# A change to a kernel

A Trainium2 kernel in raw Bass. Each change is traced through the code before it is run; then its result is given, and at the end why.

## The inputs

From the reference program:

~~~python
D_MODEL = 1024
BATCH = 1
SEQ = 1024
DEPTH = 1
DEC_BATCH = 8
DEC_SEQ = 4
PAST_LEN = 8192
PAGE_SIZE = 128
GROUP_DIM = 64
W_A = 6 * GROUP_DIM
W_B = 4 * GROUP_DIM
W_C = 6 * GROUP_DIM
D_MIX = W_A + W_B + W_C
D_IN = 2 * W_A + W_B + 3 * W_C
CONV_A_WIDTH = 31
CONV_A_HIST = CONV_A_WIDTH - 1
POOL_WINDOWS = (2, 4, 8, 16)
POOL_GROUP = W_B // len(POOL_WINDOWS)
POOL_HIST = max(POOL_WINDOWS) - 1
CONV_C_WIDTH = 3
CONV_C_HIST = CONV_C_WIDTH - 1
N_EXPERT_GROUPS = 4
EXPERTS_PER_GROUP = 4
N_EXPERTS = N_EXPERT_GROUPS * EXPERTS_PER_GROUP
TOP_K = 2
D_EXPERT = 512
LN_EPS = 1e-5
DEEPNORM_ALPHA = (2 * DEPTH) ** 0.25
DEEPNORM_BETA = (8 * DEPTH) ** -0.25
kernel_name = 'hybrid_conv_pool_shortconv_hiermoe_step'
_drawn_inputs = setup_inputs
def setup_inputs(seed: int = 0) -> dict:
    key = jax.random.key(seed)
    ks = jax.random.split(key, 32)
    f = jnp.float32
    nrm = lambda k, shape, s: jax.random.normal(k, shape, f) * s
    L = DEPTH
    return {
        'x_prompt': nrm(ks[0], (BATCH, SEQ, D_MODEL), 1.0),
        'x_sample': nrm(ks[1], (DEC_BATCH, DEC_SEQ, D_MODEL), 1.0),
        'state_conv_a': nrm(ks[2], (L, DEC_BATCH, CONV_A_HIST, W_A), 0.5),
        'state_pool_b': nrm(ks[3], (L, DEC_BATCH, POOL_HIST, W_B), 1.0),
        'state_conv_c': nrm(ks[4], (L, DEC_BATCH, CONV_C_HIST, W_C), 0.5),
        'w_in': nrm(ks[5], (L, D_MODEL, D_IN), D_MODEL ** -0.5),
        'b_in': nrm(ks[6], (L, D_IN), 0.02),
        'conv_a_w': nrm(ks[7], (L, CONV_A_WIDTH, W_A), CONV_A_WIDTH ** -0.5),
        'conv_a_b': nrm(ks[8], (L, W_A), 0.02),
        'ln_a_g': 1.0 + nrm(ks[9], (L, W_A), 0.02),
        'ln_a_b': nrm(ks[10], (L, W_A), 0.02),
        'w_pool': nrm(ks[11], (L, len(POOL_WINDOWS), POOL_GROUP, POOL_GROUP), POOL_GROUP ** -0.5),
        'pool_scale': 1.0 + nrm(ks[12], (L, W_B), 0.1),
        'conv_c_w': nrm(ks[13], (L, CONV_C_WIDTH, W_C), CONV_C_WIDTH ** -0.5),
        'w_out': nrm(ks[14], (L, D_MIX, D_MODEL), DEEPNORM_BETA * D_MIX ** -0.5),
        'b_out': nrm(ks[15], (L, D_MODEL), 0.02),
        'ln1_g': 1.0 + nrm(ks[16], (L, D_MODEL), 0.02),
        'ln1_b': nrm(ks[17], (L, D_MODEL), 0.02),
        'w_router_group': nrm(ks[18], (L, D_MODEL, N_EXPERT_GROUPS), D_MODEL ** -0.5),
        'b_router_group': nrm(ks[19], (L, N_EXPERT_GROUPS), 0.01),
        'w_router_expert': nrm(ks[20], (L, D_MODEL, N_EXPERTS), D_MODEL ** -0.5),
        'b_router_expert': nrm(ks[21], (L, N_EXPERTS), 0.01),
        'w_gate': nrm(ks[22], (L, N_EXPERTS, D_MODEL, D_EXPERT), D_MODEL ** -0.5),
        'w_up': nrm(ks[23], (L, N_EXPERTS, D_MODEL, D_EXPERT), D_MODEL ** -0.5),
        'w_down': nrm(ks[24], (L, N_EXPERTS, D_EXPERT, D_MODEL), DEEPNORM_BETA * D_EXPERT ** -0.5),
        'ln2_g': 1.0 + nrm(ks[25], (L, D_MODEL), 0.02),
        'ln2_b': nrm(ks[26], (L, D_MODEL), 0.02),
    }
def setup_inputs(seed=0):
    import zlib
    import numpy as np
    out = dict(_drawn_inputs(seed))
    spreads = {}
    factors = {'conv_a_b': 4.577,
     'ln_a_g': 20.035,
     'ln_a_b': 41.254,
     'b_out': 11.719,
     'b_router_group': 22.072,
     'b_router_expert': 20.41,
     'ln2_g': 21.992,
     'ln2_b': 21.958,
     'pool_scale': 3.786,
     'state_conv_c': 2.714}
    for name, (base, spread) in spreads.items():
        noise = np.random.default_rng([zlib.crc32(name.encode()), seed]).standard_normal(out[name].shape)
        drawn = base * np.exp(spread * noise) if base else spread * noise
        out[name] = __import__('jax').numpy.asarray(drawn.astype(out[name].dtype))
    for name, factor in factors.items():
        out[name] = (out[name] * factor).astype(out[name].dtype)
    return out
~~~

## The kernel

This version passes the check below. Parts that the changes do not touch are left out, as marked.

~~~python
from contextlib import ExitStack
import concourse.bass as bass
from concourse import mybir
F32 = mybir.dt.float32
F32R = mybir.dt.float32r
BF16 = mybir.dt.bfloat16
I32 = mybir.dt.int32
U32 = mybir.dt.uint32
ALU = mybir.AluOpType
ACT = mybir.ActivationFunctionType
AX = mybir.AxisListType.X
ds = bass.ds
P = 128
D = 1024
SEQ, DECB, DECT = 1024, 8, 4
NS = DECB * DECT
TOK = SEQ + NS
KD = D // P
NT = (TOK + P - 1) // P
GRP = TOK // 3
LASTP = SEQ - 2 * GRP
WA, WB, WC = 384, 256, 384
CA, CB, CC = WA // P, WB // P, WC // P
D_IN = 2 * WA + WB + 3 * WC
NCH = D_IN // P
TAPS, HA = 31, 30
HB = 15
HC = 2
NG, EPG = 4, 4
NE = NG * EPG
F = 512
KF = F // P
# ... lines 33 to 39 stand in the diff
         + [b for c in range(CC) for b in (BLK_CG + c, BLK_H + c)] + [BLK_BG + c for c in range(CC)])
LA, LAS = HA + SEQ, HA + DECT
EXTA = CA * (LA + DECB * LAS)
LB, LBS = HB + SEQ, HB + DECT
LC, LCS = HC + SEQ, HC + DECT
OFF_B = 2 * 2 * D
OFF_C = OFF_B + CB * (LB + DECB * LBS)
OFF_STAGE = OFF_C + CC * (LC + DECB * LCS)
OFF_BC = 4 * 2 * D
RAWW = OFF_BC + 3 * D
class Tally:
    def __init__(self, sem):
        self.sem, self.n = sem, 0
    def __call__(self, ins, by=1):
        ins.then_inc(self.sem, by)
        self.n = self.n + by
        return self.n
def build(nc, x_prompt, x_sample, st_a, st_b, st_c, w_in, b_in, conv_a_w, conv_a_b, ln_a_g, ln_a_b,
          w_pool, pool_scale, conv_c_w, w_out, b_out, ln1_g, ln1_b, w_rg, b_rg, w_re, b_re,
# ... lines 59 to 64 stand in the diff
        def sb(name, shape, dt):
            return ctx.enter_context(nc.sbuf_tensor(name, shape, dt))
        sems = {}
        def S(name):
            if name not in sems:
                sems[name] = ctx.enter_context(nc.semaphore(name))
            return sems[name]
        BIG = sb("BIG", [P, 2 * KD * TOK], F32R)
        WD = sb("WD", [P, 2 * KF * D], F32R)
        TH = sb("TH", [P, 3 * D], F32R)
        RAW = sb("RAW", [P, RAWW], F32)
        MIX = sb("MIX", [P, KD * TOK], F32)
        F2 = sb("F2", [P, 4 * TOK], F32)
        C = sb("C", [P, 912], F32)
        TRI = sb("TRI", [P, 2, P], BF16)
        NTI = sb("NTI", [P, 2 * NE + 1], I32)
# ... lines 81 to 90 left out
        wrt = const(KD * (NG + NE))
        brt = const(NG + NE)
        winv, wmin, tpos, rcnt = const(CB), const(CB), const(HB + 1), const(CB * (HB + 1))
        epsc, zc = const(1), const(1)
        def pcol(block):
            return pcB[:, block:block + 1] if isinstance(block, int) else pcB[:, ds(block, 1)]
        COL_CB, COL_G, COL_B, COL_PS, COL_CW = NCH, NCH + 3, NCH + 6, NCH + 9, NCH + 11
        xT = BIG[:, :].rearrange("p (s k t) -> p s k t", s=2, k=KD)
        wo = (BIG[:, :].rearrange("p (s x) -> p s x", s=2)[:, :, 0:KD * D].rearrange("p s (k n) -> p s k n", k=KD))
        win = WD[:, 0:4 * D].rearrange("p (q s k m) -> p q s k m", q=2, s=2, k=KD)
        mhl = WD[:, 4 * D:8 * D].rearrange("p (q s k m) -> p q s k m", q=2, s=2, k=KD)
        wd = WD[:, :].rearrange("p (s k n) -> p s k n", s=2, k=KF)
        xe = TH[:, 0:2 * D].rearrange("p (s k m) -> p s k m", s=2, k=KD)
        he = TH[:, 2 * D:3 * D].rearrange("p (s k m) -> p s k m", s=2, k=KF)
# ... lines 105 to 112 left out
        unit = [RAW[:, u * 2 * D:(u + 1) * 2 * D] if u < 4 else MIX[:, (u - 4) * 2 * D:(u - 3) * 2 * D]
                for u in range(6)]
        bc_g1, bc_b1, bc_bo = (RAW[:, OFF_BC + i * D:OFF_BC + (i + 1) * D] for i in range(3))
        mix = MIX[:, :].rearrange("p (c t) -> p c t", c=KD)
        gs = F2[:, 0:TOK]
        xrow = ([F2[:, 0:D], F2[:, TOK:TOK + D]] + [MIX[:, (2 + i) * D:(3 + i) * D] for i in range(NT - 3)]
                + [RAW[:, OFF_STAGE:OFF_STAGE + D]])
        wraw = [F2[:, 2 * TOK:2 * TOK + D], F2[:, 2 * TOK + D:2 * TOK + 2 * D]]
        trow = [F2[:, i * TOK:i * TOK + D] for i in range(3)]
        x1T = F2[:, 3 * TOK:3 * TOK + D].rearrange("p (k m) -> p k m", k=KD)
        moff = [4 * D]
# ... lines 124 to 128 left out
        def bank(b, n=512, rows=P):
            return PS[0:rows, b, 0:n]
# ... lines 131 to 140 left out
        it = mx(NTAB)
# ... lines 142 to 146 left out
        OHB = mx(2 * NT * NE).rearrange("p (k i e) -> p k i e", k=2, i=NT)
        OH1, OH2 = (OHB[:, k].rearrange("p i (g j) -> p i g j", g=NG) for k in range(2))
        prod = mx(NT * NE).rearrange("p (i g j) -> p i g j", i=NT, g=NG)
        Mb = mx(NT * NE // 2).bitcast(BF16).rearrange("p (i e) -> p i e", i=NT)
        ntf, inc, exc, ci, ci2 = (mx(NE) for _ in range(5))
# ... lines 152 to 155 left out
        oht = RAW[:, OFF_BC + NT * P:OFF_BC + NT * (P + 2 * NTAB)].bitcast(BF16
                  ).rearrange("p (k i h m) -> p k i h m", k=2, i=NT, h=2)
        ohe = RAW[:, OFF_BC + NT * (P + 2 * NTAB):OFF_BC + NT * (P + 4 * NTAB)
                  ].rearrange("p (k i m) -> p k i m", k=2, i=NT)
        tabf = mx(2 * NTAB)
        table = mx(NTAB).bitcast(U32)
        idxc = mx(1).bitcast(U32)
        diag = mx(4 * P).rearrange("p (q c m) -> p q c m", q=2, c=2)
        carrier = mx(4)
        xg, yrow, hid = F2[:, 0:D], F2[:, TOK:TOK + D], F2[:, 2 * TOK:2 * TOK + F]
        x1c = [RAW[:, i * D:(i + 1) * D] for i in range(8)] + [RAW[:, OFF_BC:OFF_BC + D]]
        bc_g2, bc_b2 = RAW[:, OFF_BC + D:OFF_BC + 2 * D], RAW[:, OFF_BC + 2 * D:OFF_BC + 3 * D]
        yg = [MIX[:, i * D:(i + 1) * D] for i in range(4)] + [F2[:, i * TOK:i * TOK + D] for i in range(4)]
# ... lines 169 to 191 left out
        def misc_ready(eng, name):
            eng.wait_ge(S("misc_done"), job_no[name] + 1)
        def taps(eng, c, n, w_of, bias, P_, S_, out, sem, base):
            for j in range(n):
                parts = [(out[:, ds(c, 1), h * 512:(h + 1) * 512],
                          P_[:, ds(c, 1), j + h * 512:j + (h + 1) * 512]) for h in range(2)]
                parts.append((out[:, ds(c, 1), SEQ:].rearrange("p a (b t) -> p (a b) t", b=DECB),
                              S_[:, ds(c, 1), :, j:j + DECT].rearrange("p a b t -> p (a b) t")))
                for h, (o, a) in enumerate(parts):
                    if j == 0 and bias is not None:
                        ins = eng.tensor_scalar(o, a, w_of(j), bias, ALU.mult, ALU.add)
                    elif j == 0:
                        ins = eng.tensor_scalar(o, a, w_of(j), None, ALU.mult)
                    else:
                        eng.wait_ge(sem, base + 3 * (j - 1) + h + 1)
# ... lines 207 to 231 stand in the diff
            eng.wait_ge(S("counts_ready"), 3)
            def one(e, splits):
                first, last = first_last(eng, e)
                with eng.If(first < last):
                    with eng.Fori(first, last) as t:
                        tile(t, e, False)
                tile(last, e, splits)
            with eng.Fori(0, NE - 1) as e:
                one(e, True)
            one(NE - 1, False)
        def load_unit(sp, e, u):
# ... lines 243 to 252 stand in the diff
            eng.wait_ge(S("mix_hi"), i + 1)
            eng.tensor_tensor(mhl[:, i % 2, 1, :, 0:M], mix[:, :, i * P:i * P + M],
                               mhl[:, i % 2, 0, :, 0:M].bitcast(F32), ALU.subtract).then_inc(S("mix_lo"), 1)
        def wo_lo(eng, u):
            eng.wait_ge(S("wo_hi"), u + 1)
            eng.tensor_tensor(unit_parts(u)[1], unit_raw(u), unit_parts(u)[0].bitcast(F32), ALU.subtract
                              ).then_inc(S("wo_lo"), 1)
        block = ctx.enter_context(nc.Block())
        @block.sync
        def _(sp):
            def load_x(i):
                sp.dma_start(xrow[i][0:rows_of(i)], xs if i == NT - 1 else xp[i * P:(i + 1) * P, :]
                             ).then_inc(S(f"x_rows{i}"), 16)
            def load_w(n, q, block_):
                src = w_in[0, :, ds(block_ * P, P)].rearrange("(k p) m -> p k m", p=P)
                sp.dma_start(wraw[q].rearrange("p (k m) -> p k m", k=KD), src).then_inc(S(f"win_raw{q}"), 16)
# ... lines 269 to 275 left out
            for src in (b_in, conv_a_b, ln_a_g, ln_a_b, pool_scale):
                n = src.shape[1] // P
                sp.dma_start(vec_rows[at:at + n, 1, :], src[0].rearrange("(c p) -> c p", p=P)
# ... lines 279 to 291 left out
            with sp.Fori(1, CA) as c:
                win_pair(2 * c, BLK_VAL + c, BLK_GATE + c)
            win_pair(N_U, BLK_U, BLK_U + 1)
            with sp.Fori(0, CC) as c:
# ... lines 296 to 303 left out
            def load_wo(u):
                sp.dma_start(unit_raw(u), w_out[0, u * 2 * P:(u + 1) * 2 * P, :].rearrange("(k p) n -> p k n", p=P)
# ... lines 306 to 329 left out
            for dst, src in ((bc_bo, b_out), (bc_g1, ln1_g), (bc_b1, ln1_b)):
                sp.dma_start(dst, src[0:1, :].to_broadcast((P, D))).then_inc(S("ln1_rows"), 16)
# ... lines 332 to 343 left out
                    sp.wait_ge(S("x1_turned"), i + 1)
                    load_t(i + 3)
                if i == 0:
                    for u in range(4):
                        sp.wait_ge(S("wo_lo"), u + 1)
                        load_unit(sp, 0, u)
            sp.wait_ge(S("mix_lo"), NT)
            for u in (4, 5):
                load_unit(sp, 0, u)
            def load_expert(e):
                for u in range(6):
                    wait_lo(sp, e - 1, u)
                    load_unit(sp, e, u)
# ... lines 357 to 367 stand in the diff
                M = rows_of(i)
                sp.dma_start(x1c[i][0:M], x1_dram[i * P:i * P + M, :]).then_inc(S(f"x1_back{i}"), 16)
            sp.dma_start(bc_g2, ln2_g[0:1, :].to_broadcast((P, D))).then_inc(S("ln2_rows"), 16)
            sp.dma_start(bc_b2, ln2_b[0:1, :].to_broadcast((P, D))).then_inc(S("ln2_rows"), 16)
            for i in range(NT):
                sp.wait_ge(S("out_ready"), i + 1)
                sp.dma_start(ys if i == NT - 1 else yp[i * P:(i + 1) * P, :], x1c[i][0:rows_of(i)]
                             ).then_inc(S("stored"), 16)
            sp.wait_ge(S("stored"), 16 * NT)
        @block.gpsimd
        def _(pool):
            own = Tally(S("pool_setup"))
            def then(ins):
# ... lines 381 to 385 left out
            own(pool.memset(epsc, EPS))
# ... lines 387 to 394 left out
            def win_lo(n, q):
                pool.wait_ge(S("win_hi"), n + 1)
                pool.tensor_tensor(win[:, q, 1], wraw[q].rearrange("p (k m) -> p k m", k=KD),
                                   win[:, q, 0].bitcast(F32), ALU.subtract).then_inc(S("win_lo"), 1)
            def gate_mul(m, n, P_, S_, c, hist):
                pool.wait_ge(S("projected"), n)
                pool.wait_ge(S("history_in"), 4)
                p_, s_ = P_[:, ds(c, 1), hist:hist + SEQ], S_[:, ds(c, 1), :, hist:hist + DECT]
# ... lines 403 to 414 left out
            pool.dma_start(wrt.rearrange("p (k c) -> p k c", k=KD)[:, :, NG:NG + NE],
                           w_re[0].rearrange("(k p) c -> p k c", p=P)).then_inc(S("router_in"), 16)
            pool.dma_start(brt[:, 0:NG], b_rg[0:1, :].to_broadcast((P, NG))).then_inc(S("router_in"), 16)
            pool.dma_start(brt[:, NG:], b_re[0:1, :].to_broadcast((P, NE))).then_inc(S("router_in"), 16)
            with pool.Fori(0, CA) as c:
# ... lines 420 to 424 left out
            def window_sum(c, i):
# ... lines 426 to 430 left out
                sums(pool.tensor_tensor(t[i % 2][:, lo:LB], a[:, lo:LB], a[:, lo - step:LB - step], ALU.add))
                sums(pool.tensor_tensor(u[i % 2][:, :, lo:LBS], b[:, :, lo:LBS], b[:, :, lo - step:LBS - step],
                                        ALU.add))
            def minus_token(c):
# ... lines 435 to 444 left out
                pool.tensor_tensor(m[:, 0:SEQ], m[:, 0:SEQ], bP[:, c, HB:], ALU.subtract).then_inc(S("pooled"), 1)
                ms = m[:, SEQ:].rearrange("p (b t) -> p b t", b=DECB)
                pool.tensor_tensor(ms, ms, bS[:, c, :, HB:], ALU.subtract).then_inc(S("pooled"), 1)
            def short_conv(c):
                o, p1, p2 = prods[c]
                pool.wait_ge(S("tap_products"), c + 1)
                pool.tensor_tensor(o, o, p1, ALU.add).then_inc(S("short_conv"), 1)
                pool.wait_ge(S("short_conv"), 2 * c + 1)
                pool.tensor_tensor(o, o, p2, ALU.add).then_inc(S("short_conv"), 1)
# ... lines 454 to 483 left out
            own2 = Tally(S("route_consts"))
            for i in range(NT - 1):
                M = rows_of(i)
                r = trow[(i + 2) % 3][0:M]
                if i + 2 < NT:
                    mix_lo(pool, i + 2)
                else:
                    pool.wait_ge(S("mix_lo"), NT)
                    for dst, n, base, step, mult in ((ig, P, 0, 1, 0), (it, NTAB, 0, 1, 0), (tokid[:, 0:NT], NT, 0, P, 0),
                                                     (tokid[:, NT:], 1, 0, 0, 1), (dsc, EPG, EPG, -1, 0)):
                        own2(pool.iota(dst, [[step, n]], base=base, channel_multiplier=mult,
                                       allow_small_or_imprecise_dtypes=True))
                pool.wait_ge(S("x1_normed"), i + 1)
# ... lines 497 to 536 stand in the diff
                M = rows_of(i)
                if i >= 4 + DVE_WEIGHS:
                    pool.wait_ge(S("y_summed"), i - 4 - DVE_WEIGHS + 1)
                elif i >= 4:
                    pool.wait_ge(S("out_weighed"), i - 4 + 1)
                for c in range(2):
                    pool.indirect_dma_start(yg[2 * (i % 4) + c][0:M], None, y_dram,
                                            bass.IndirectOffsetOnAxis(ap=slot[0:M, c, i:i + 1], axis=0)
                                            ).then_inc(S(f"y_back{i % 4}"), 16)
            for i in range(4):
                gather_y(i)
            pool.wait_ge(S("ln2_rows"), 32)
            for i in range(NT - 1):
                M = rows_of(i)
# ... lines 551 to 553 left out
                if i in POOL_SCALES:
                    pool.wait_ge(S("out_normed"), i + 1)
                    pool.tensor_tensor(x1c[i][0:M], x1c[i][0:M], bc_g2[0:M], ALU.mult).then_inc(S("out_scaled_pool"), 1)
                    pool.wait_ge(S("out_scaled_pool"), POOL_SCALES.index(i) + 1)
                else:
                    pool.wait_ge(S("out_scaled"), DVE_SCALES.index(i) + 1)
                pool.tensor_tensor(x1c[i][0:M], x1c[i][0:M], bc_b2[0:M], ALU.add).then_inc(S("out_ready"), 1)
        @block.scalar
        def _(act):
            def win_hi(n, q):
                act.wait_ge(S(f"win_raw{q}"), 16 * ((n - q) // 2 + 1) if isinstance(n, int) else (n - q) * 8 + 16)
                act.activation(win[:, q, 0], wraw[q].rearrange("p (k m) -> p k m", k=KD), ACT.Copy
                               ).then_inc(S("win_hi"), 1)
            win_hi(0, 0)
            def x_hi(i, q, M):
                act.wait_ge(S("x_turned"), i + 1)
                for h in range(2):
                    act.activation(xT[:, 0, 4 * h:4 * h + 4, ds(i * P, M)],
                                   bank(2 * q + h).rearrange("p (k m) -> p k m", k=4)[:, :, 0:M], ACT.Copy
                                   ).then_inc(S("x_hi"), 1)
            with act.Fori(0, 2) as i:
# ... lines 575 to 586 left out
            def to_ext(n, q, col_, P_, S_, c, hist, func=ACT.Identity):
                evacuate(n, q, col_, func,
                         lambda a, m: P_[:, ds(c, 1), hist + a:hist + a + m].rearrange("p a t -> p (a t)"),
                         S_[:, ds(c, 1), :, hist:hist + DECT].rearrange("p a b t -> p (a b) t"))
# ... lines 591 to 602 left out
            with act.Fori(1, CA) as c:
# ... lines 604 to 607 left out
            def window_scale(c):
                act.wait_ge(S("window_sums"), 4 if c == 0 else 12)
                m = mix[:, CA + c]
                for h in range(2):
                    r = slice(64 * h, 64 * h + 64)
                    w = winv[r, c:c + 1]
                    act.activation(m[r, HB + 1:SEQ], wsum_p[h][r, 2 * HB + 1:LB], ACT.Copy, scale=w)
                    mm = act.activation(m[r, SEQ:].rearrange("p (b t) -> p b t", b=DECB), wsum_s[h][r, :, HB:],
                                        ACT.Copy, scale=w)
                mm.then_inc(S("window_scaled"), 1)
            def tap_products(c):
# ... lines 619 to 621 left out
                for j in range(3):
                    w = pcol(COL_CW + j * CC + c)
                    act.activation(prods[c][j][:, 0:SEQ], cP[:, c, j:j + SEQ], ACT.Copy, scale=w)
                    mm = act.activation(prods[c][j][:, SEQ:].rearrange("p (b t) -> p b t", b=DECB),
                                        cS[:, c, :, j:j + DECT], ACT.Copy, scale=w)
# ... lines 627 to 640 left out
            def state_out(name, dst, rows, n, sem):
                misc_ready(act, name)
                act.activation(dst[0:rows], bank(MB[name], n, rows), ACT.Copy).then_inc(S(sem), 1)
# ... lines 644 to 647 left out
            for name, h, dst, rows in (("b01", 0, out_b[:, 0, :], nb0 * LBS), ("b01", 1, out_b[:, 1, :], (DECB - nb0) * LBS),
                                       ("b2", 0, out_b[:, 2, :], HB)):
                act.activation(dst[0:rows], bank(MB[name], 512, rows)[:, h * WB:(h + 1) * WB], ACT.Copy
                               ).then_inc(S("state_out_bc"), 1)
            state_out("a3", out_ap, HA, WA, "state_out_bc")
            for c in range(CB):
                for g in range(3):
                    misc_ready(act, f"p{c}{g}")
                    act.activation(mix[:, CA + c, g * GRP:(g + 1) * GRP], bank(MB[f"p{c}{g}"], GRP), ACT.Copy,
# ... lines 657 to 669 left out
            def deviation(g):
                misc_ready(act, f"v{g}")
                act.activation(stdev[g], bank(MB[f"v{g}"], GRP), ACT.Sqrt, bias=epsc, scale=1.0 / WA
# ... lines 673 to 686 left out
            def wo_hi(u):
                act.wait_ge(S("xT_used" if u < 3 else "multiplied"), u + 1 if u < 3 else NCH)
                act.wait_ge(S(f"wo_raw{u}"), 16)
                act.activation(unit_parts(u)[0], unit_raw(u), ACT.Copy).then_inc(S("wo_hi"), 1)
            def mix_hi(i):
                M = rows_of(i)
                act.activation(mhl[:, i % 2, 0, :, 0:M], mix[:, :, i * P:i * P + M], ACT.Copy).then_inc(S("mix_hi"), 1)
# ... lines 694 to 698 left out
            act.wait_ge(S("swished"), 3 * CA)
            act.wait_ge(S("pool_out"), 6)
            act.wait_ge(S("short_done"), 3 * CC)
            mix_hi(0)
            wo_hi(2)
            wo_hi(3)
            mix_hi(1)
            def turn_copy(i):
                M = rows_of(i)
                act.wait_ge(S("x1_turned"), i + 1)
                act.wait_ge(S("routed"), i)
                act.activation(x1T[:, :, 0:M], PS[:, 4:6, :].rearrange("p b (k m) -> p (b k) m", k=4)[:, :, 0:M],
                               ACT.Copy).then_inc(S("x1T_ready"), 1)
# ... lines 712 to 718 stand in the diff
                    act.wait_ge(S("out_multiplied"), i + 1)
                    mix_hi(i + 2)
                if i == NT - 1:
                    act.wait_ge(S("out_multiplied"), NT)
                    hi_unit(0, 0)
                act.wait_ge(S("stats1"), i + 1)
                act.activation(sd[i % 2][0:M], mv[i % 2][0:M, 1:2], ACT.Sqrt, bias=epsc[0:M]).then_inc(S("stdev1"), 1)
                if i == NT - 1:
                    turn_copy(i - 1)
                act.wait_ge(S("norm1"), 2 * (i + 1))
                r = trow[(i + 2) % 3][0:M]
                act.activation(r, r, ACT.Identity, bias=nmr[i % 2][0:M], scale=rstd[i % 2][0:M]
                               ).then_inc(S("x1_normed"), 1)
# ... lines 732 to 743 left out
            def xe_hi(t):
                act.wait_ge(S("xe_turned"), t + 1)
                act.activation(xe[:, 0], PS[:, 2:4, :].rearrange("p b (k m) -> p (b k) m", k=4), ACT.Copy
                               ).then_inc(S("xe_hi"), 1)
            for h, sem in enumerate(("half_turned", "xe_turned")):
                act.wait_ge(S(sem), 1)
                act.activation(xe[:, 0, 4 * h:4 * h + 4], bank(2 + h).rearrange("p (k m) -> p k m", k=4), ACT.Copy
                               ).then_inc(S("half_hi" if h == 0 else "xe_hi"), 1)
            def tile(t, e, last):
                act.wait_ge(S("first_half"), t + 1)
                act.activation(hid[:, 0:256], bank(0)[:, 0:256], ACT.Silu).then_inc(S("silu_done"), 1)
                act.wait_ge(S("hid_turned"), 2 * t + 1)
                act.activation(he[:, 0, 0:2, :], bank(4)[:, 0:256].rearrange("p (k m) -> p k m", k=2), ACT.Copy
                               ).then_inc(S("he_hi"), 1)
                if last:
                    for u in (0, 1):
                        act.wait_ge(S("unit_used"), 6 * t + u + 1)
                        hi_unit(e + 1, u)
                act.wait_ge(S("unit_used"), 6 * t + 4)
                act.activation(hid[:, 256:512], bank(1)[:, 0:256], ACT.Silu).then_inc(S("silu_done"), 1)
                xe_hi(t + 1)
                act.wait_ge(S("hid_turned"), 2 * t + 2)
                act.activation(he[:, 0, 2:4, :], bank(4)[:, 256:512].rearrange("p (k m) -> p k m", k=2), ACT.Copy
                               ).then_inc(S("he_hi"), 1)
                if last:
# ... lines 769 to 775 stand in the diff
                        hi_unit(e + 1, u)
            expert_tiles(act, tile)
            def diagonals(i):
                for c in range(2):
                    act.activation(diag[:, i % 2, c], ident, ACT.Copy, scale=wgt[:, c, i:i + 1]
                                   ).then_inc(S("diag_made"), 1)
            diagonals(DVE_WEIGHS)
            diagonals(DVE_WEIGHS + 1)
            for i in range(NT):
                M = rows_of(i)
                act.wait_ge(S(f"x1_back{i}"), 16)
                act.activation(x1c[i][0:M], x1c[i][0:M], ACT.Copy, scale=ALPHA).then_inc(S("x1_alpha"), 1)
            for i in range(NT):
# ... lines 789 to 793 left out
                act.activation(sd[i % 2][0:M], mv[i % 2][0:M, 1:2], ACT.Sqrt, bias=epsc[0:M]).then_inc(S("stdev2"), 1)
# ... lines 795 to 798 left out
        def _(dve):
# ... lines 800 to 811 left out
            def x_lo(i, q, M):
                for h in range(2):
                    dve.wait_ge(S("x_hi"), 2 * i + h + 1)
                    dve.tensor_tensor(xT[:, 1, 4 * h:4 * h + 4, ds(i * P, M)],
                                      bank(2 * q + h).rearrange("p (k m) -> p k m", k=4)[:, :, 0:M],
                                      xT[:, 0, 4 * h:4 * h + 4, ds(i * P, M)].bitcast(F32), ALU.subtract
                                      ).then_inc(S("x_lo"), 1)
            with dve.Fori(0, 2) as i:
# ... lines 820 to 834 left out
            def conv_a(c):
                dve.wait_ge(S("gate_mul"), 2 * (c + 1))
                taps(dve, c, TAPS, lambda j: pcA[:, ds(j * CA + c, 1)], pcol(COL_CB + c), aP, aS, mix,
                     S("conv_taps"), 3 * TAPS * c)
            with dve.Fori(0, CA) as c:
                conv_a(c)
            for g in range(3):
                misc_ready(dve, f"m{g}")
                for c in range(CA):
                    m = mix[:, c, g * GRP:(g + 1) * GRP]
                    dve.scalar_tensor_tensor(m, bank(MB[f"m{g}"], GRP), -1.0 / WA, m, ALU.mult, ALU.add
# ... lines 846 to 853 left out
            def short_mul(c):
                dve.wait_ge(S("multiplied"), N_BG + c + 1)
                dve.wait_ge(S("short_conv"), 2 * (c + 1))
                for g in range(3):
                    m = mix[:, 5 + c, g * GRP:(g + 1) * GRP]
                    dve.scalar_tensor_tensor(m, bank(3 * (c % 2) + g, GRP), pcol(BLK_BG + c), m, ALU.add, ALU.mult
# ... lines 860 to 885 left out
            def logits(i):
                M = rows_of(i)
                dve.wait_ge(S("routed"), i + 1)
                dve.tensor_tensor(L[0:M, i, :], bank(6, NG + NE, M), brt[0:M], ALU.add).then_inc(S("logits"), 1)
            for i in range(NT):
# ... lines 891 to 893 left out
                dve.scalar_tensor_tensor(r, r, ALPHA, bc_bo[0:M], ALU.mult, ALU.add).then_inc(S("residual"), 1)
                dve.wait_ge(S("residual"), i + 1)
                dve.wait_ge(S("out_multiplied"), i + 1)
                for h in range(2):
                    dve.tensor_tensor(r[:, h * 512:(h + 1) * 512], bank(2 * (i % 2) + h, rows=M),
                                      r[:, h * 512:(h + 1) * 512], ALU.add).then_inc(S("out_taken"), 1)
                dve.wait_ge(S("out_taken"), 2 * (i + 1))
                if i >= 2:
                    dve.wait_ge(S("x1_normed"), i - 1)
                stats(i, r, "1")
                scales(i, "1")
                if i > 1:
                    logits(i - 2)
            dve.wait_ge(S("x1_normed"), NT)
            dve.wait_ge(S("x1_scaled"), NT - 1)
            dve.tensor_tensor(r, r, bc_g1[0:M], ALU.mult).then_inc(S("x1_scaled"), 1)
            logits(NT - 2)
# ... lines 911 to 917 stand in the diff
                dve.wait_ge(step.sem, step(ins))
            def over(a, n):
                return a.rearrange("p (i o) -> p i o", o=1).to_broadcast((P, NT, n))
            def last4(a):
                return a.rearrange("p (o c) -> p o c", o=1).to_broadcast((P, NT, NG))
            dve.wait_ge(S("logits"), NT)
            dve.wait_ge(S("logits_cleared"), 1)
            dve.wait_ge(S("route_consts"), 5)
            G, E = L[:, :, 0:NG], L[:, :, NG:]
            def first_max(v, top, eq, ohv, m):
                do(dve.tensor_reduce(top, v, AX, ALU.max))
                do(dve.tensor_tensor(eq, v, over(top, NG), ALU.is_equal))
                do(dve.tensor_tensor(eq, eq, last4(dsc), ALU.mult))
# ... lines 931 to 935 left out
            dve.tensor_tensor(gd, G, over(gmax, NG), ALU.subtract).then_inc(S("logits_less"), 1)
            do(dve.tensor_tensor(prod, E.rearrange("p i (g j) -> p i g j", g=NG),
                                 ohg.rearrange("p i (g o) -> p i g o", o=1).to_broadcast((P, NT, NG, EPG)), ALU.mult))
            do(dve.tensor_reduce(esel, prod.rearrange("p i g j -> p i j g"), AX, ALU.add))
            first_max(esel, v1, eq, oh1, m9)
            do(dve.scalar_tensor_tensor(esel2, oh1, -3.0e38, esel, ALU.mult, ALU.add))
            first_max(esel2, v2, eq, oh2, m9)
            dve.tensor_tensor(dv, v2, v1, ALU.subtract).then_inc(S("logits_less"), 1)
# ... lines 944 to 947 left out
            do(dve.tensor_tensor(Mb, flat[0], flat[1], ALU.add))
# ... lines 949 to 951 left out
            counts_ps = bank(7)[:, NT * NE:(NT + 1) * NE]
            ciI, ci2I = ci.bitcast(I32), ci2.bitcast(I32)
            do(dve.tensor_scalar(ciI, counts_ps, float(P - 1), None, ALU.add))
            do(dve.tensor_scalar(ci2I, ciI, 7, None, ALU.logical_shift_right))
            do(dve.tensor_scalar(ntf, ci2I, 1.0, None, ALU.max))
            do(dve.tensor_tensor_scan(inc, ones[:, 0:NE], ntf, 0.0, ALU.mult, ALU.add))
            do(dve.tensor_tensor(exc, inc, ntf, ALU.subtract))
            dve.tensor_copy(NTI[:, 0:NE], exc).then_inc(S("counts_ready"), 1)
            dve.tensor_scalar(NTI[:, NE:2 * NE], inc, -1.0, None, ALU.add).then_inc(S("counts_ready"), 1)
            dve.tensor_scalar(NTI[:, 2 * NE:], inc[:, NE - 1:], -1.0, float(YT), ALU.mult, ALU.add
                              ).then_inc(S("counts_ready"), 1)
            ri, rhi, rlo, rlf, tcol, slf = r18
            rk = bank(7, NT * NE).rearrange("p (i e) -> p i e", i=NT)
            key = prod.rearrange("p i g j -> p i (g j)")
            do(dve.scalar_tensor_tensor(key, exc.rearrange("p (o e) -> p o e", o=1).to_broadcast((P, NT, NE)), float(P),
                                        rk, ALU.mult, ALU.add))
            do(dve.tensor_tensor(OHB, OHB, key.rearrange("p (k i) e -> p k i e", k=1).to_broadcast((P, 2, NT, NE)),
                                 ALU.mult))
            do(dve.tensor_reduce(slf, OHB, AX, ALU.add))
# ... lines 971 to 978 left out
            four = (P, 2, NT, NTAB)
# ... lines 980 to 982 left out
                                                                                   ).to_broadcast(four), ALU.mult))
            do(dve.tensor_scalar(oht[:, :, :, 1, :], ohe, tokid[:, NT:], None, ALU.mult))
            for c in range(2):
                dve.tensor_tensor(ohp[:, c], ig.rearrange("p (i m) -> p i m", i=1).to_broadcast((P, NT, P)),
                                  rlf[:, c].rearrange("p (i m) -> p i m", m=1).to_broadcast((P, NT, P)),
                                  ALU.is_equal).then_inc(S("one_hot"), 1)
            dve.wait_ge(S("exps"), 2)
            do(dve.tensor_reduce(gsum, ge, AX, ALU.add))
            do(dve.reciprocal(gp, gsum))
            do(dve.tensor_scalar(rs, ex, 1.0, None, ALU.add))
            do(dve.reciprocal(rs, rs))
            do(dve.tensor_tensor(wgt[:, 0], rs, gp, ALU.mult))
            do(dve.tensor_tensor(wgt[:, 1], wgt[:, 0], ex, ALU.mult))
# ... lines 996 to 1001 stand in the diff
                                  xe[:, 0].bitcast(F32), ALU.subtract).then_inc(S("xe_lo"), 1)
            for h, sem in enumerate(("half_hi", "xe_hi")):
                dve.wait_ge(S(sem), 1)
# ... lines 1005 to 1010 stand in the diff
                    v = hid[:, h * 256:(h + 1) * 256]
                    dve.tensor_tensor(v, v, bank(h)[:, 256:512], ALU.mult).then_inc(S("hidden"), 1)
                def he_lo(h):
                    dve.wait_ge(S("he_hi"), 2 * t + h + 1)
                    dve.tensor_tensor(he[:, 1, 2 * h:2 * h + 2, :],
                                      bank(4)[:, h * 256:(h + 1) * 256].rearrange("p (k m) -> p k m", k=2),
                                      he[:, 0, 2 * h:2 * h + 2, :].bitcast(F32), ALU.subtract).then_inc(S("he_lo"), 1)
                hidden(0)
                he_lo(0)
# ... lines 1020 to 1029 stand in the diff
            dve.wait_ge(S("ln2_rows"), 32)
            def finish(i):
                M = rows_of(i)
                dve.wait_ge(S("out_normed"), i + 1)
                dve.tensor_tensor(x1c[i][0:M], x1c[i][0:M], bc_g2[0:M], ALU.mult).then_inc(S("out_scaled"), 1)
            for i in range(NT):
                M = rows_of(i)
                o = x1c[i][0:M]
                dve.wait_ge(S("x1_alpha"), i + 1)
                if i < DVE_WEIGHS:
                    dve.wait_ge(S(f"y_back{i}"), 32)
                    for c in range(2):
                        dve.scalar_tensor_tensor(o, yg[2 * i + c][0:M], wgt[0:M, c, i:i + 1], o, ALU.mult, ALU.add
# ... lines 1043 to 1045 left out
                else:
                    dve.wait_ge(S("y_summed"), i - DVE_WEIGHS + 1)
                    dve.tensor_tensor(o, o, PS[0:M, 2 * (i % 2):2 * (i % 2) + 2, :].rearrange("p b n -> p (b n)"),
                                      ALU.add).then_inc(S("out_weighed"), 1)
# ... lines 1050 to 1059 left out
            dve.tensor_tensor(x1c[NT - 1][0:NS], x1c[NT - 1][0:NS], bc_b2[0:NS], ALU.add).then_inc(S("out_ready"), 1)
        @block.tensor
        def _(pe):
            def turn(out, in_, n):
                return pe.transpose(out, in_, ident[0:n, 0:n])
            pe.wait_ge(S("ident_ready"), 2)
            for i in range(NT):
# ... lines 1067 to 1070 left out
                for c in range(KD):
                    mm = turn(bank(2 * q + c // 4)[:, (c % 4) * P:(c % 4) * P + M], xrow[i][0:M, c * P:(c + 1) * P], M)
# ... lines 1073 to 1086 left out
            def turn_small():
                pe.wait_ge(S("vectors_in"), 16 * 7)
                turn(bank(4, TAPS * CA), vec_rows[0:TAPS * CA, 0, :], TAPS * CA).then_inc(S("small_turned"), 1)
                turn(bank(4)[:, P:P + 37], vec_rows[0:37, 1, :], 37).then_inc(S("small_turned"), 1)
                pe.wait_ge(S("states_in"), 16 * 4)
                for h in range(2):
                    for c in range(CA):
                        mm = turn(bank(5 + h)[:, c * 120:(c + 1) * 120], hist_a[0:120, h, c * P:(c + 1) * P], 120)
                    mm.then_inc(S("small_turned"), 1)
                for c in range(CB):
                    mm = turn(bank(7)[:, c * 120:(c + 1) * 120], hist_b[0:120, c * P:(c + 1) * P], 120)
                mm.then_inc(S("small_turned"), 1)
                for c in range(CC):
                    mm = turn(bank(7)[:, 256 + c * 16:256 + (c + 1) * 16], hist_c[0:16, c * P:(c + 1) * P], 16)
# ... lines 1101 to 1106 left out
            with pe.Fori(1, (N_BG) // 2) as i:
# ... lines 1108 to 1116 left out
            def summed(name, src):
                o = job(name)
                for c in range(CA):
                    mm = pe.matmul(o[:, 0:GRP], ones, src(c), start=(c == 0), stop=(c == CA - 1))
                mm.then_inc(S("misc_done"), 1)
            def turn_rows(name, *srcs, chunks):
                o = job(name)
                for h, src in enumerate(srcs):
                    for c in range(chunks):
                        r = src(c)
                        mm = turn(o[0:r.shape[1], (h * chunks + c) * P:(h * chunks + c + 1) * P], r, P)
# ... lines 1128 to 1167 left out
            def route(i):
# ... lines 1169 to 1173 left out
                for c in range(KD):
                    mm = pe.matmul(bank(6, NG + NE, M), x1T[:, c, 0:M], wrt[:, c * 20:(c + 1) * 20],
                                   start=(c == 0), stop=(c == KD - 1))
                mm.then_inc(S("routed"), 1)
            def turn_x1(i):
# ... lines 1179 to 1182 left out
                for c in range(KD):
                    mm = turn(bank(4 + c // 4)[:, (c % 4) * P:(c % 4) * P + M],
# ... lines 1185 to 1208 left out
            rk = bank(7, NT * NE)
            mflat = Mb.rearrange("p i e -> p (i e)")
            pe.matmul(rk, TRI[:, 0, :], mflat, start=True, stop=False, skip_group_check=True)
            for i in range(NT - 1):
                n = NT - 1 - i
                pe.matmul(rk.rearrange("p (i e) -> p i e", i=NT)[:, i + 1:, :], TRI[:, 1, :],
                          Mb[:, i:i + 1, :].to_broadcast((P, n, NE)), start=False, stop=(i == NT - 2),
                          skip_group_check=True)
            for i in range(NT):
                mm = pe.matmul(bank(7)[:, NT * NE:(NT + 1) * NE], TRI[:, 1, :], Mb[:, i, :],
                               start=(i == 0), stop=(i == NT - 1), skip_group_check=True)
            mm.then_inc(S("ranked"), 1)
            for c in range(2):
                pe.wait_ge(S("one_hot"), c + 1)
                for i in range(NT):
                    M = rows_of(i)
                    mm = pe.matmul(bank(6, 2 * NTAB), ohp[0:M, c, i], oht[0:M, c, i].rearrange("p h m -> p (h m)"),
                                   start=(c + i == 0), stop=(c == 1 and i == NT - 1))
            mm.then_inc(S("table_sum"), 1)
            def turn_xe(t):
                pe.wait_ge(S("rows_in"), 16 * t + 16)
                for c in range(KD):
                    mm = turn(bank(2 + c // 4)[:, (c % 4) * P:(c % 4 + 1) * P], xg[:, c:D:KD], P)
# ... lines 1232 to 1238 stand in the diff
                mm = turn(bank(2 + c // 4)[:, (c % 4) * P:(c % 4 + 1) * P], xg[:, c:D:KD], P)
                if c == KD // 2 - 1:
                    mm.then_inc(S("half_turned"), 1)
            mm.then_inc(S("xe_turned"), 1)
            def tile(t, e, last):
                pe.wait_ge(S("xe_lo"), t + 1)
                for h in range(2):
                    for c in range(KD):
                        if h == 0 and c % 2 == 0:
                            wait_lo(pe, e, c // 2)
                        for xs_, ws in ((0, 0), (0, 1), (1, 0)):
                            w = wo[:, ws, c, :].rearrange("p (s f) -> p s f", s=2)[:, :, h * 256:(h + 1) * 256]
                            mm = pe.matmul(bank(h), xe[:, xs_, c, :], w, start=(c == 0 and xs_ + ws == 0),
# ... lines 1252 to 1261 left out
                pe.wait_ge(S("y_copied"), t + 1)
# ... lines 1263 to 1289 left out
_INS = ["x_prompt", "x_sample", "state_conv_a", "state_pool_b", "state_conv_c", "w_in", "b_in", "conv_a_w",
        "conv_a_b", "ln_a_g", "ln_a_b", "w_pool", "pool_scale", "conv_c_w", "w_out", "b_out", "ln1_g", "ln1_b",
        "w_router_group", "b_router_group", "w_router_expert", "b_router_expert", "w_gate", "w_up", "w_down",
        "ln2_g", "ln2_b"]
_OUTS = [(1, SEQ, D), (DECB, DECT, D), (1, 1, HA, WA), (1, DECB, HA, WA), (1, 1, HB, WB), (1, DECB, HB, WB),
         (1, 1, HC, WC), (1, DECB, HC, WC)]
def kernel(**inputs):
# ... lines 1297 to 1302 left out
    for name in _INS:
        a = _np.ascontiguousarray(inputs[name])
        arrays[f"in_{name}"] = a
        args.append(nc.dram_tensor(f"in_{name}", a.shape, _mybir.dt.from_np(a.dtype), kind="ExternalInput").ap())
    for i, shape in enumerate(_OUTS):
        args.append(nc.dram_tensor(f"out_{i}", shape, _mybir.dt.float32, kind="ExternalOutput").ap())
# ... lines 1309 to 1311 left out
~~~

## The check

Each version is built for the chip and then run in the instruction-level simulator with its race detector on. The run must end, and the outputs must be finite and agree with the reference within bounds. A version can fail by a data race, a semaphore race, a deadlock, NaN or inf, wrong values, a read of memory that it has not written, or a refusal by the build. The simulator fills memory that was never written with NaN and refuses most reads of bytes that still belong to an earlier tile. The race detector takes semaphore waits and drains, with what follows from them, as order. Queue order serves between TensorE's matmuls and transposes, except in the row-tile case below; on another engine it does not order a compute instruction's write after an earlier compute instruction's read, whatever the distance. It also counts as data races, when nothing orders them, two engines on one PSUM bank and 32-partition quadrant, reads included; two matmuls from different row tiles of one tiling mode into one bank and quadrant; and two Pool instructions in which different Q7 cores both read or both write the same 16 partitions, the cores being counted from each operand's start partition. A wait on an engine's compute instruction covers its earlier compute instructions. Most reads of SBUF or PSUM bytes last written under another tensor's name are refused, padding included.

## Change 1, to the kernel above

~~~diff
--- before.py
+++ after.py
@@ -33,7 +33,7 @@
 EPS = 1e-5
 ALPHA = 2.0 ** 0.25
 MAXT = (2 * TOK + NE * (P - 1)) // P
-NTAB = MAXT + 2
+NTAB = MAXT + 3
 YT = MAXT + 1
 BLK_VAL, BLK_GATE, BLK_U, BLK_BG, BLK_CG, BLK_H = 0, CA, 2 * CA, 2 * CA + CB, 2 * CA + CB + CC, 2 * CA + CB + 2 * CC
 ORDER = ([b for c in range(CA) for b in (BLK_VAL + c, BLK_GATE + c)] + [BLK_U, BLK_U + 1]
@@ -59,6 +59,7 @@
           w_gate, w_up, w_down, ln2_g, ln2_b, y_p, y_s, na_p, na_s, nb_p, nb_s, nc_p, nc_s):
     x1_dram = nc.dram_tensor("x1_rows", (TOK, D), F32).ap()
     y_dram = nc.dram_tensor("expert_rows", (YT * P, D), F32).ap()
+    first_dram = nc.dram_tensor("first_store", (P, 1), F32).ap()
     xp, xs = x_prompt[0], x_sample.rearrange("b t d -> (b t) d")
     yp, ys = y_p[0], y_s.rearrange("b t d -> (b t) d")
     with ExitStack() as ctx:
@@ -207,25 +208,28 @@
                         ins = eng.scalar_tensor_tensor(o, a, w_of(j), o, ALU.mult, ALU.add)
                     ins.then_inc(sem, 1)
         N_U, N_C, N_BG = 2 * CA, 2 * CA + CB, 2 * CA + CB + 2 * CC
-        LO_MOST, LO_REST = (0, 2, 3, 4), (1, 5)
         DVE_WEIGHS = 3
         POOL_SCALES = (1, 4)
         DVE_SCALES = tuple(i for i in range(NT) if i not in POOL_SCALES)
-        def lo_sem(u):
-            return S("unit_lo_most" if u in LO_MOST else "unit_lo_rest")
         def wait_lo(eng, e, u):
-            units = LO_MOST if u in LO_MOST else LO_REST
-            eng.wait_ge(lo_sem(u), len(units) * e + units.index(u) + 1)
+            eng.wait_ge(S("unit_lo"), 6 * e + u + 1)
         def lo_unit(eng, e, u):
-            h, l = unit_parts(u)
+            _h, l = unit_parts(u)
             eng.wait_ge(S("unit_hi"), 6 * e + u + 1)
-            eng.tensor_tensor(l, unit_raw(u), h.bitcast(F32), ALU.subtract).then_inc(lo_sem(u), 1)
+            eng.tensor_tensor(by_row(u, l), raw_rows(u), by_row(u, unit_parts(u)[0].bitcast(F32)), ALU.subtract
+                              ).then_inc(S("unit_lo"), 1)
         def unit_parts(u):
             if u < 4:
                 return wo[:, 0, 2 * u:2 * u + 2, :], wo[:, 1, 2 * u:2 * u + 2, :]
             return wd[:, 0, 2 * (u - 4):2 * (u - 3), :], wd[:, 1, 2 * (u - 4):2 * (u - 3), :]
         def unit_raw(u):
             return unit[u].rearrange("p (k n) -> p k n", k=2)
+        def raw_rows(u):
+            if u < 4:
+                return unit[u].rearrange("p (s k f) -> p k s f", s=2, k=2)
+            return unit_raw(u)
+        def by_row(u, part):
+            return part.rearrange("p k (s f) -> p k s f", s=2) if u < 4 else part
         def first_last(eng, e):
             return [eng.value_load(NTI[0:1, ds(e + h * NE, 1)], min_val=0, max_val=MAXT - 1) for h in range(2)]
         def expert_tiles(eng, tile):
@@ -243,10 +247,11 @@
             if u < 4:
                 for h, w in enumerate((w_gate, w_up)):
                     src = w[0, ds(e, 1)].rearrange("a (p k) f -> p (a k) f", p=P)[:, 2 * u:2 * u + 2, :]
-                    sp.dma_start(unit_raw(u)[:, :, h * F:(h + 1) * F], src).then_inc(S(f"unit_raw{u}"), 16)
+                    sp.dma_start(unit[u][:, h * D:(h + 1) * D].rearrange("p (k f) -> p k f", k=2), src
+                                 ).then_inc(S(f"unit_raw{u}"), 16)
             else:
                 v = u - 4
-                src = w_down[0, ds(e, 1), v * 2 * P:(v + 1) * 2 * P, :].rearrange("a (k p) n -> p (a k) n", p=P)
+                src = w_down[0, ds(e, 1), v * 2 * P:(v + 1) * 2 * P, :].rearrange("a (p k) n -> p (a k) n", k=2)
                 sp.dma_start(unit_raw(u), src).then_inc(S(f"unit_raw{u}"), 16)
         def mix_lo(eng, i):
             M = rows_of(i)
@@ -357,11 +362,11 @@
             load_expert(1)
             sp.wait_ge(S("counts_ready"), 3)
             sp.wait_ge(S("x1_stored"), 16 * NT)
+            with sp.Fori(2, NE) as e:
+                load_expert(e)
             _first, last = first_last(sp, NE - 1)
             with sp.Fori(last + 1, YT) as t:
                 sp.dma_start(y_dram[ds(t * P, P), :], x1_dram[0:P, :]).then_inc(S("rest_filled"), 16)
-            with sp.Fori(2, NE) as e:
-                load_expert(e)
             for u in range(6):
                 wait_lo(sp, NE - 1, u)
             for i in range(NT):
@@ -497,40 +502,39 @@
                 pool.tensor_tensor(r, r, bc_g1[0:M], ALU.mult).then_inc(S("x1_scaled"), 1)
                 pool.wait_ge(S("x1_scaled"), i + 1)
                 pool.tensor_tensor(r, r, bc_b1[0:M], ALU.add).then_inc(S("x1_ready"), 1)
-            pool.memset(carrier[:, 0:1], 0.0).then_inc(S("y_free"), 1)
             pool.memset(carrier[:, 1:2], 0.0).then_inc(S("y_copied"), 1)
+            pool.wait_ge(S("y_copied"), 1)
+            pool.dma_start(first_dram, carrier[:, 1:2]).then_inc(S("y_stored"), 16)
+            def index(t):
+                pool.tensor_copy(idxc, table[:, ds(t, 1)]).then_inc(S("index_copied"), 1)
             def gather(t):
-                pool.tensor_copy(idxc, table[:, ds(t, 1)]).then_inc(S("index_copied"), 1)
                 pool.wait_ge(S("index_copied"), t + 1)
                 pool.tensor_tensor(carrier[:, 0:1], epsc, epsc, ALU.add)
                 pool.indirect_dma_start(xg, None, x1_dram, bass.IndirectOffsetOnAxis(ap=idxc, axis=0)
                                         ).then_inc(S("rows_in"), 16)
-            for u in (0, 2, 3, 4):
-                lo_unit(pool, 0, u)
             pool.wait_ge(S("table_ready"), 1)
+            index(0)
             pool.wait_ge(S("x1_stored"), 16 * NT)
             gather(0)
-            pool.wait_ge(S("unit_lo_rest"), 1)
-            lo_unit(pool, 0, 5)
+            pool.wait_ge(S("rows_in"), 16)
+            index(1)
             pool.wait_ge(S("xe_turned"), 1)
             gather(1)
+            pool.wait_ge(S("rows_in"), 32)
+            index(2)
             def tile(t, e, last):
-                if last:
-                    lo_unit(pool, e + 1, LO_REST[0])
                 pool.wait_ge(S("xe_turned"), t + 2)
                 gather(t + 2)
                 pool.wait_ge(S("y_copied"), t + 2)
                 pool.dma_start(y_dram[ds(t * P, P), :], yrow).then_inc(S("y_stored"), 16)
-                if last:
-                    lo_unit(pool, e + 1, LO_REST[1])
-                pool.wait_ge(S("y_stored"), 16 * t + 16)
-                pool.tensor_tensor(carrier[:, 1:2], epsc, epsc, ALU.add).then_inc(S("y_free"), 1)
+                pool.wait_ge(S("rows_in"), 16 * t + 48)
+                index(t + 3)
             pool.wait_ge(S("counts_ready"), 3)
             _first, last = first_last(pool, NE - 1)
             rest = pool.value_load(NTI[0:1, 2 * NE:], min_val=1, max_val=YT)
             expert_tiles(pool, tile)
             pool.wait_ge(S("rest_filled"), 16 * rest)
-            pool.wait_ge(S("y_stored"), 16 * last + 16)
+            pool.wait_ge(S("y_stored"), 16 * last + 32)
             pool.wait_ge(S("rows_in"), 16 * last + 48)
             pool.tensor_tensor(carrier[:, 2:3], epsc, epsc, ALU.add)
             def gather_y(i):
@@ -712,7 +716,7 @@
             def hi_unit(e, u):
                 h, _l = unit_parts(u)
                 act.wait_ge(S(f"unit_raw{u}"), (32 if u < 4 else 16) * (e + 1))
-                act.activation(h, unit_raw(u), ACT.Copy).then_inc(S("unit_hi"), 1)
+                act.activation(by_row(u, h), raw_rows(u), ACT.Copy).then_inc(S("unit_hi"), 1)
             for i in range(NT):
                 M = rows_of(i)
                 if i + 2 < NT:
@@ -769,7 +773,7 @@
                     for u in (2, 3):
                         hi_unit(e + 1, u)
                 act.wait_ge(S("unit_used"), 6 * t + 6)
-                act.wait_ge(S("y_free"), t + 1)
+                act.wait_ge(S("y_stored"), 16 * t + 16)
                 act.activation(yrow, PS[:, 5:7, :].rearrange("p b n -> p (b n)"), ACT.Copy).then_inc(S("y_copied"), 1)
                 if last:
                     for u in (4, 5):
@@ -911,7 +915,7 @@
             dve.wait_ge(S("x1_scaled"), NT)
             dve.wait_ge(S("x1_ready"), NT - 1)
             dve.tensor_tensor(r, r, bc_b1[0:M], ALU.add).then_inc(S("x1_ready"), 1)
-            lo_unit(dve, 0, 1)
+            lo_unit(dve, 0, 0)
             logits(NT - 1)
             step = Tally(S("route_steps"))
             def do(ins):
@@ -996,6 +1000,8 @@
             dve.wait_ge(S("table_sum"), 1)
             do(dve.tensor_copy(tabf, bank(6, 2 * NTAB)))
             dve.tensor_tensor(table, tabf[:, 0:NTAB], tabf[:, NTAB:], ALU.add).then_inc(S("table_ready"), 1)
+            lo_unit(dve, 0, 1)
+            lo_unit(dve, 0, 2)
             def xe_lo(t):
                 dve.wait_ge(S("xe_hi"), t + 1)
                 dve.tensor_tensor(xe[:, 1], PS[:, 2:4, :].rearrange("p b (k m) -> p (b k) m", k=4),
@@ -1005,6 +1011,8 @@
                 ins = dve.tensor_tensor(xe[:, 1, 4 * h:4 * h + 4], bank(2 + h).rearrange("p (k m) -> p k m", k=4),
                                         xe[:, 0, 4 * h:4 * h + 4].bitcast(F32), ALU.subtract)
             ins.then_inc(S("xe_lo"), 1)
+            for u in (3, 4, 5):
+                lo_unit(dve, 0, u)
             def tile(t, e, last):
                 def hidden(h):
                     dve.wait_ge(S("silu_done"), 2 * t + h + 1)
@@ -1020,10 +1028,12 @@
                 if last:
                     lo_unit(dve, e + 1, 0)
                 hidden(1)
+                if last:
+                    lo_unit(dve, e + 1, 1)
                 he_lo(1)
                 xe_lo(t + 1)
                 if last:
-                    for u in (2, 3, 4):
+                    for u in (2, 3, 4, 5):
                         lo_unit(dve, e + 1, u)
             expert_tiles(dve, tile)
             dve.memset(carrier[:, 3:4], 0.0).then_inc(S("tiles_left"), 1)
@@ -1232,7 +1242,7 @@
                 mm.then_inc(S("xe_turned"), 1)
             def turn_hid(h):
                 for c in (2 * h, 2 * h + 1):
-                    mm = turn(bank(4)[:, c * P:(c + 1) * P], hid[:, c * P:(c + 1) * P], P)
+                    mm = turn(bank(4)[:, c * P:(c + 1) * P], hid[:, h * 256 + c % 2:(h + 1) * 256:2], P)
                 mm.then_inc(S("hid_turned"), 1)
             pe.wait_ge(S("rows_in"), 16)
             for c in range(KD):
~~~

### Trace

1. Hunks in order.
 - `NTAB` MAXT+2 to MAXT+3: sizes `it`, `tabf`, `table`, `oht`, `ohe`, bank 6.
 - New DRAM tensor `first_dram` (P,1).
 - `unit_lo` replaces two semaphores; `raw_rows` and `by_row` views are added.
 - `load_unit`: gate/up raw layout becomes (s k f); `w_down` rows split as (p k).
 - sp: the `y_dram` filler moves behind `load_expert`.
 - Pool: `y_free` and all Pool `lo_unit` calls go; a first store is added; `index` is split from `gather`; final `y_stored` count changes.
 - ACT: `hi_unit` views; `yrow` copy waits on `y_stored`.
 - DVE: takes every `lo_unit`.
 - PE: `turn_hid` reads `hid` with step 2.

2. Table size. MAXT = (2112+2032)//128 = 32, so NTAB = 35 and YT = 33. The largest tile is 31, so `index(t + 3)` reads column 34, the last of 35. Unmatched columns sum to token 0, which `x1_dram` holds. `oht` needs 2·9·2·35 = 1260 bf16 = 630 words, and its slice is NT·2·NTAB = 630. `ohe` needs 630 words, slice 630. The end is 1152+1260 = 2412 of the 3072 words behind OFF_BC; it reached 2376 before, already inside the third of the three rows, so no new buffer is touched. `mx` grows by 4 words; its total cannot be formed. Bank 6 holds 70 words.

3. Do the raw layouts still give the same weights? `unit[u][:, h*D:(h+1)*D]` is viewed "p (k f)", 2·512 = 1024. `raw_rows` gives element (k,s,f) at s·1024+k·512+f. `by_row` sends it to column s·512+f of chunk k, the old destination. Both views are [128,2,2,512]. Three free dims match the three 3-D patterns of the Trainium skill on DVE scalar operands, and the passing `OHB` multiply has as many. All addresses are 4-byte; PSUM is not involved.

4. Does the down product still contract matching rows? "a (p k) n" with k=2 puts row 256v+2p+k on partition p, chunk 2v+k. `turn_hid(h)` for c=2h+k takes `hid[:, h*256 + c % 2:(h+1)*256:2]`; for h=1, c=3 it is 257, 259, ..., 511, which is 128 columns. Partition p of chunk c holds 256h+2p+k. Both sides permute alike. The half h slice stays within the columns that `hidden(h)` made.

5. Order of `unit_lo`. DVE issues (0,0), (0,1), (0,2), then 3, 4, 5; inside a last tile it issues 0, then 1, then 2..5. Each increment therefore meets 6e+u+1 in order: expert 1 unit 0 gives 7, expert 15 unit 5 gives 96. Only DVE increments it.

6. Can DVE and ACT lock? Startup: `lo_unit(dve, 0, 0)` needs `unit_hi` 1, which ACT gives after `out_multiplied` NT and `unit_raw0`; DVE has issued the last residual and stats work those need. The old code waited for `unit_hi` 2 at this point, a stronger demand. Units 1 and 2 come after `exps` and `table_ready`. ACT's remaining first `hi_unit` calls are in left-out lines; the old DVE and Pool needed them before the tiles too. Tile t last: ACT does silu 0, `he_hi`, hi 0 and 1, silu 1. DVE does `hidden(0)`, `he_lo(0)`, lo 0, `hidden(1)`, lo 1. Hi 1 precedes silu 1, so lo 1 adds no cycle. `he_lo(1)` needs `he_hi` 2t+2, which needs `hidden` 2t+2, issued before lo 1. Lo 2..5 follow `xe_lo(t+1)`, while ACT makes hi 2, 3, then `yrow`, hi 4, 5, none of which needs those lo units.

7. Does DVE overwrite a low half still read by PE? Each lo waits for its hi, and hi waits for `unit_used` of that unit, or for `out_multiplied` NT at the start. Raw reuse: `load_expert(e)` waits 6(e−1)+u+1; lo follows hi, so both readers are finished. This closes it.

8. Does the first store start the counts properly? Memset of `carrier[:, 1:2]` raises `y_copied` to 1; Pool waits for it, then the DMA reads those bytes and gives `y_stored` 16. ACT cannot raise `y_copied` before `y_stored` 16, so wait ≥1 has one source. `carrier[:, 1:2]` is not written again. The two (128,1) F32 operands match, and nothing reads `first_dram`.

9. `y_stored` trips. t=0: ACT waits 16, copies, `y_copied` 2; Pool waits 2 and stores, giving 32. t=1: ACT waits 32. t=31: ACT waits 512 = first plus 31 stores. Store t+1 is issued only after ACT saw store t complete, so no two are in flight on the semaphore. Final 16·last+32 equals first plus last+1 stores. The removed Pool wait is thus replaced by ACT's wait on `yrow`.

10. Is `idxc` rewritten while a gather reads it? `index(0)`, gather 0, wait 16, `index(1)`, gather 1, wait 32, `index(2)`. In tile t: gather(t+2), then wait 16t+48, which is exactly t+3 gathers, then `index(t+3)`. Gather(t+2) waits `index_copied` t+3. The full increment means landed data by the Trainium skill on DMA. `xg` is still guarded by `xe_turned` t+2. Total rows_in at the end is 16·last+48, as waited.

11. Could the later filler block? It writes tiles last+1..32, while Pool writes 0..last. Pool waits for it only after `expert_tiles`; sp's loads need DVE, ACT and PE, which do not wait for the filler. Its count YT−(last+1) equals `rest`. Loading expert 1 needs lo(0,5), which depends on `x1_stored`; the old Pool lo 5 also followed gather 0, so no new dependency on a later sp line is visible.

12. Pool no longer makes low halves before `gather_y` overwrites MIX[:, 0:4D]. Could DVE still read raw units 4 or 5? Pool waits `y_copied` last+2; ACT copied after `unit_used` 6·last+6; PE used units 4 and 5 of expert 15 after their lo. That PE wait is in left-out lines, though `wait_lo` is its interface. The `hid`, `xg` and `yrow` regions are covered by the same chain and by `rows_in`, and the last store's read of `yrow` by the wait on `y_stored`.

13. Weighing: no fault emerges. The riskiest new access is ACT's overwrite of `yrow` without `y_free`; `act.wait_ge(S("y_stored"), 16 * t + 16)` closes it. Next is the step-2 `hid` read, matched by the `w_down` split. Remaining doubt lies in left-out lines and the tiny first store. The forecast is a pass.

Verdict before the run: it passes the check (chance of passing: 88 in 100).

### Result

The version passed the check. It also gave the right result on a Trainium2 chip.

## Why change 1 passed

A near version failed with a data race:

~~~text
RaceCondition: Single-core race (core 0)
WRITE(MIX) without proper synchronization with prior op READ(MIX) that updates y_stored to 16, but this WRITE only waited on y_stored >= 0. The prior op is SDMA packets on SWDGE queue 0 (qPoolDynamic) engines 0,1,2,3,4,5,6,7,8,9,10,11,12,13,14,15 (#8 on engine 0).
Prior Instruction I-589 :  PL DMACopy wait:S[y_copied]>=1 out=[dt.float32@first_store_set:[[4, 128], [1, 4]]] in=[dt.float32@MIX_set+6125:[[8448, 128], [1, 4]]] queue=qPoolDynamic mode=Copy oob_is_err=True cce_op=AluOpType.bypass single_packet=False ant_dge_precooked=False  update:S[y_stored]+=16
[cut]
~~~

From that version to this one:

~~~diff
--- before.py
+++ after.py
@@ -60,5 +60,5 @@
     x1_dram = nc.dram_tensor("x1_rows", (TOK, D), F32).ap()
     y_dram = nc.dram_tensor("expert_rows", (YT * P, D), F32).ap()
-    first_dram = nc.dram_tensor("first_store", (P, 4), F32).ap()
+    first_dram = nc.dram_tensor("first_store", (P, 1), F32).ap()
     xp, xs = x_prompt[0], x_sample.rearrange("b t d -> (b t) d")
     yp, ys = y_p[0], y_s.rearrange("b t d -> (b t) d")
@@ -503,7 +503,7 @@
                 pool.wait_ge(S("x1_scaled"), i + 1)
                 pool.tensor_tensor(r, r, bc_b1[0:M], ALU.add).then_inc(S("x1_ready"), 1)
-            pool.memset(carrier[:, 0:4], 0.0).then_inc(S("y_copied"), 1)
+            pool.memset(carrier[:, 1:2], 0.0).then_inc(S("y_copied"), 1)
             pool.wait_ge(S("y_copied"), 1)
-            pool.dma_start(first_dram, carrier).then_inc(S("y_stored"), 16)
+            pool.dma_start(first_dram, carrier[:, 1:2]).then_inc(S("y_stored"), 16)
             def index(t):
                 pool.tensor_copy(idxc, table[:, ds(t, 1)]).then_inc(S("index_copied"), 1)
~~~

The place most easily broken is the added first store on Pool. It reads `carrier[:, 1:2]` and raises `y_stored` to 16, but Pool itself does not wait for that count before going on. Soon afterwards `gather(0)` runs `pool.tensor_tensor(carrier[:, 0:1], epsc, epsc, ALU.add)`. The waits between them are on `table_ready`, `x1_stored` and `index_copied`, and none of these follows from the store's completion.

The narrow slice keeps this correct: the DMA reads column 1 and the compute instruction writes column 0. The near version used `pool.dma_start(first_dram, carrier)`, four columns. Its message gives the read as `MIX_set+6125:[[8448, 128], [1, 4]]` and says the write "only waited on y_stored >= 0". The message does not print the writing instruction; it is likely the column 0 write in `gather(0)`.

Column 2 is written after `y_stored` reaches `16 * last + 32`, which includes the first store. DVE's `carrier[:, 3:4]` memset follows all its tiles. These depend on `yrow` copies that waited for `y_stored`.

The deciding rule comes from the message: a write over bytes that an unfinished DMA reads needs something that orders it after that read, such as a wait on that DMA's semaphore. The Trainium skill on DMA agrees that only the full increment marks completion.

The trace in hindsight. The forecast was right. Step 8 decided it: the DMA reads `carrier[:, 1:2]`, and that column "is not written again". It did not set the store beside its neighbour, the column 0 write in `gather(0)`, and step 13 ranked the `yrow` overwrite as riskier.



Step 2 left the `mx` total open; the pass settles that it fits, and the near message places `carrier` at word 6125 of 8448. Step 6 rested on left-out lines for ACT's first `hi_unit` calls, and step 12 on PE's `wait_lo` for units 4 and 5. The pass shows neither one stalled or raced in this run.

To carry over. When an added DMA reads part of a small scratch tensor and its issuer does not wait for it, compare the exact columns it reads with every later write to that tensor, the next instructions of the same engine first.
